# A change to a kernel

A Trainium2 kernel in raw Bass. Each change is traced through the code before it is run; then its result is given, and at the end why.

## The inputs

From the reference program:

~~~python
D_MODEL = 1024
BATCH = 1
SEQ = 512
DEPTH = 2
N_MEM = 256
N_EVEN = (DEPTH + 1) // 2
N_ODD = DEPTH // 2
ALPHA = (2.0 * DEPTH) ** 0.25
BETA = (8.0 * DEPTH) ** -0.25
LN_EPS = 1e-5
NEG = -1e30
POOL_WIDTH = D_MODEL // 2
POOL_WINDOWS = (2, 4, 8, 16)
POOL_GROUP = POOL_WIDTH // len(POOL_WINDOWS)
NSA_HEADS = 8
NSA_KV_HEADS = 2
NSA_HEAD_DIM = (D_MODEL // 2) // NSA_HEADS
NSA_GROUP = NSA_HEADS // NSA_KV_HEADS
CMP_BLOCK = 32
CMP_STRIDE = 16
SEL_BLOCK = 64
SEL_COUNT = 16
WINDOW = 512
Q_BLOCK = 128
N_BRANCH = 3
FORCE_SCORE = 1e4
ROPE_THETA = 500000.0
ROT_DIM = NSA_HEAD_DIM // 4
Q_WIDTH = NSA_HEADS * NSA_HEAD_DIM
KV_WIDTH = NSA_KV_HEADS * NSA_HEAD_DIM
GATE_WIDTH = NSA_HEADS * N_BRANCH
EVEN_SPLITS = (POOL_WIDTH, Q_WIDTH, GATE_WIDTH) + (KV_WIDTH,) * (2 * N_BRANCH)
EVEN_IN_WIDTH = sum(EVEN_SPLITS)
RNN_WIDTH = 1280
RNN_BLOCKS = 10
RNN_BLOCK_W = RNN_WIDTH // RNN_BLOCKS
CONV_WIDTH = 4
LRU_C = 8.0
X_HEADS = 4
X_HEAD_DIM = D_MODEL // X_HEADS
~~~

The reference program's inputs, by name, type and shape:

~~~text
x: float32 [1, 512, 1024]
mem: float32 [1, 256, 1024]
positions: int32 [1, 512]
e_w_in: float32 [1, 1024, 1816]
e_pool_w: float32 [1, 4, 128, 128]
e_pool_scale: float32 [1, 512]
e_cmp_pos_k: float32 [1, 32, 64]
e_cmp_pos_v: float32 [1, 32, 64]
e_cmp_wk: float32 [1, 2048, 64]
e_cmp_wv: float32 [1, 2048, 64]
e_w_out: float32 [1, 1024, 1024]
o_w_in: float32 [1, 1024, 2560]
o_conv_w: float32 [1, 4, 1280]
o_conv_b: float32 [1, 1280]
o_wa: float32 [1, 10, 128, 128]
o_ba: float32 [1, 1280]
o_wx: float32 [1, 10, 128, 128]
o_bx: float32 [1, 1280]
o_lambda: float32 [1, 1280]
o_w_out: float32 [1, 1280, 1024]
x_wq: float32 [2, 1024, 1024]
x_wkv: float32 [2, 1024, 2048]
x_wo: float32 [2, 1024, 1024]
f_w_up: float32 [2, 1024, 5632]
f_w_down: float32 [2, 2816, 1024]
ln_g: float32 [2, 3, 1024]
ln_b: float32 [2, 3, 1024]
~~~

## The kernel

This version passes the check below. Parts that the changes do not touch are left out, as marked.

~~~python
from contextlib import ExitStack
import numpy as np
import concourse.bass as bass
from concourse import mybir
F32 = mybir.dt.float32
F32R = mybir.dt.float32r
BF16 = mybir.dt.bfloat16
I32 = mybir.dt.int32
ALU = mybir.AluOpType
ACT = mybir.ActivationFunctionType
AX = mybir.AxisListType
P = 128
D = 1024
KT = D // P
SEQ = 512
TT = SEQ // P
MEM = 256
MT = MEM // P
DEPTH = 2
ALPHA = (2.0 * DEPTH) ** 0.25
EPS = 1e-5
NEG = -1e30
WINDOWS = (2, 4, 8, 16)
HEADS, KV_HEADS, HD = 8, 2, 64
GROUP = HEADS // KV_HEADS
GATES = HEADS * 3
CMP_BLOCK, CMP_STRIDE = 32, 16
NCMP = (SEQ - CMP_BLOCK) // CMP_STRIDE + 1
ROT = HD // 4
HALF = ROT // 2
RNN = 1280
RT = RNN // P
X_HEADS, X_HD = 4, D // 4
FFN = 2816
FT = FFN // P
PAD = 16
CONV = 4
COLS = 512
BANK = 512
RING = 4
C_ID = 0
C_CAUSAL = C_ID + P
C_PINV = C_CAUSAL + P
C_INVF = C_PINV + 4 * PAD
C_CMASK = C_INVF + HALF
C_ROWOK = C_CMASK + TT * 32
C_END = C_ROWOK + TT
V_POSK, V_POSV = 0, CMP_BLOCK
V_PSCALE = 2 * CMP_BLOCK
V_CONVW = V_PSCALE + 4
V_CONVB = V_CONVW + CONV * RT
V_BA = V_CONVB + RT
V_BX = V_BA + RT
V_LAM = V_BX + RT
V_END = V_LAM + RT
E_Q = 512
E_GATE = 1024
E_KV = E_GATE + GATES
E_KS = E_KV + 256
def shape_constants():
    c = np.zeros((P, C_END), np.float32)
    c[:, C_ID:C_ID + P] = np.eye(P)
    q, k = np.arange(P)[:, None], np.arange(P)[None, :]
    c[:, C_CAUSAL:C_CAUSAL + P] = np.where(k <= q, 0.0, NEG)
    for g, w in enumerate(WINDOWS):
        c[:, C_PINV + g * PAD:C_PINV + (g + 1) * PAD] = 1.0 / np.minimum(np.arange(PAD) + 1, w)
    c[:, C_INVF:C_INVF + HALF] = np.float32(500000.0) ** (-np.arange(HALF, dtype=np.float32) * np.float32(2.0) / np.float32(ROT))
    for t in range(TT):
        ends = np.arange(32) * CMP_STRIDE + CMP_BLOCK - 1
        tok = t * P + np.arange(P)
        c[:, C_CMASK + t * 32:C_CMASK + (t + 1) * 32] = np.where(ends[None, :] <= tok[:, None], 0.0, NEG)
        c[:, C_ROWOK + t] = tok >= CMP_BLOCK - 1
    return c
def plan_groups():
# ... lines 75 to 81 left out
    for l in range(DEPTH):
        if l:
            g += [("oin0", KT, 4, 0), ("oin1", KT, 4, 0), ("ra0", 0, 4, 0), ("ia0", 0, 4, 0)]
            g += [("oin2", KT, 4, 0), ("ra1", 0, 4, 0), ("ia1", 0, 4, 0)]
            g += [("oin3", KT, 4, 0), ("ra2", 0, 2, 0), ("ia2", 0, 2, 0), ("oin4", KT, 4, 0)]
            g += [("oout0", RT, 0, 4), ("oout1", RT, 0, 4)]
        g += [(f"ln{l}0_0", 0, 4, 4), (f"ln{l}0_1", 0, 4, 4)]
        g += [(f"q{l}_0", KT, 4, 0), (f"q{l}_1", KT, 4, 0), (f"xattn{l}", 0, 0, 0)]
# ... lines 90 to 100 left out
PLAN = plan_groups()
INDEX = {name: i for i, (name, _, _, _) in enumerate(PLAN)}
CHUNK0 = {name: sum(k for _, k, _, _ in PLAN[:i]) for name, i in INDEX.items()}
ACT_BEFORE = {name: sum(a for _, _, a, _ in PLAN[:i]) for name, i in INDEX.items()}
DVE_BEFORE = {name: sum(v for _, _, _, v in PLAN[:i]) for name, i in INDEX.items()}
ACT_AFTER = {name: ACT_BEFORE[name] + PLAN[i][2] for name, i in INDEX.items()}
DVE_AFTER = {name: DVE_BEFORE[name] + PLAN[i][3] for name, i in INDEX.items()}
RG_SETS = [(6, 4, "oin0", 0), (2, 4, "oin1", 0), (0, 2, "oin2", 2)]
GATE_SETS = [(8, 2, "oin2"), (4, 4, "oin3"), (0, 4, "oin4")]
Y_ORDER = [first + j for first, tiles, _ in GATE_SETS for j in range(tiles)]
OIN_COL = [2048, 1536, 1024, 512, 0]
BRANCHES = ("sel", "win", "cmp")
UNITS = [u for qb in range(TT) for u in
         [(qb, "cmp", 0, HEADS)] + [(qb, b, hh, 2) for b in ("sel", "win") for hh in range(0, HEADS, 2)]]
GATE_OF = {"cmp": 0, "sel": 1, "win": 2}
def unit_blocks(u):
    qb, b, _, heads = UNITS[u]
    return [(kb, r) for kb in range(1 if b == "cmp" else qb + 1) for r in range(heads)]
PT_BEFORE = [sum((len(unit_blocks(v)) + 3) // 4 for v in range(u)) for u in range(len(UNITS) + 1)]
def hybrid_trunk(nc, a, out):
    ctx = ExitStack()
    with ctx:
        def at(name, shape, dt, offset):
            return nc.alloc_sbuf_tensor_at(name, shape, dt, offset=offset)
        cur = [16512]
        def place(name, shape, dt):
            n = int(np.prod(shape[1:])) * mybir.dt.size(dt)
            o = cur[0]
            cur[0] += (n + 31) // 32 * 32
            return at(name, shape, dt, o), o
        x_res, _ = place("x_res", [P, TT, D], F32)
        fm_hi, _ = place("fm_hi", [P, KT, SEQ], F32R)
        fm_lo, _ = place("fm_lo", [P, KT, SEQ], F32R)
        w_raw, _ = place("w_raw", [P, RING, COLS], F32)
        w_hi, _ = place("w_hi", [P, RING, COLS], F32R)
        w_lo, _ = place("w_lo", [P, RING, COLS], F32R)
        k_mem, _ = place("k_mem", [P, KT, MEM], F32)
        v_mem, o_v = place("v_mem", [P, MT, D], F32)
# ... lines 139 to 160 left out
        G = cur[0]
# ... lines 162 to 196 left out
        R = m0
# ... lines 198 to 209 left out
        ps = ctx.enter_context(nc.psum_tensor("ps", [P, 8, BANK], F32))
        def sem(name):
            return ctx.enter_context(nc.semaphore(name))
        w_landed = [sem(f"w_landed{i}") for i in range(RING)]
        s_x = [sem(f"s_x{t}") for t in range(TT)]
        s_consts, s_mem, s_rows, s_pos = sem("s_consts"), sem("s_mem"), sem("s_rows"), sem("s_pos")
# ... lines 216 to 236 left out
        def chunk_sources():
            def rows(w, k, cols, n):
                return [(w[k * P:(k + 1) * P, cols:cols + n], 0, n)]
            for name, steps, _, _ in PLAN:
                for k in range(steps):
                    kind, n = name.split("_")[0], int(name.split("_")[1]) if "_" in name else 0
                    if name in ("ein0", "ein1"):
                        yield rows(a["e_w_in"][0], k, 512 * int(name[3]), 512)
                    elif name == "ein2":
                        yield rows(a["e_w_in"][0], k, E_KS, 512)
                    elif name == "ein3":
                        yield rows(a["e_w_in"][0], k, E_GATE, GATES + 256)
                    elif name[:4] == "eout":
                        yield rows(a["e_w_out"][0], k, 512 * int(name[4]), 512)
                    elif name[:4] == "oout":
                        yield rows(a["o_w_out"][0], Y_ORDER[k], 512 * int(name[4]), 512)
                    elif name[:3] == "oin":
                        yield rows(a["o_w_in"][0], k, OIN_COL[int(name[3])], 512)
                    elif kind[0] == "k":
                        yield rows(a["x_wkv"][int(kind[1])], k, 512 * n, 512)
                    elif kind[0] == "v":
                        yield rows(a["x_wkv"][int(kind[1])], k, D + 512 * n, 512)
                    elif kind[0] == "q":
                        yield rows(a["x_wq"][int(kind[1])], k, 512 * n, 512)
                    elif kind[:2] == "wo":
                        yield rows(a["x_wo"][int(kind[2])], k, 512 * n, 512)
                    elif kind[:2] == "dn":
                        yield rows(a["f_w_down"][int(kind[2])], k, 512 * n, 512)
                    else:
                        assert kind[:2] == "up", name
                        w = a["f_w_up"][int(kind[2])]
                        yield [(w[k * P:(k + 1) * P, 256 * n:256 * n + 256], 0, 256),
                               (w[k * P:(k + 1) * P, FFN + 256 * n:FFN + 256 * n + 256], 256, 256)]
        CHUNKS = list(chunk_sources())
        LANDS = [0] * RING
        LANDED = []
        for c, pieces in enumerate(CHUNKS):
            LANDS[c % RING] += 16 * len(pieces)
            LANDED.append(LANDS[c % RING])
        WIDTH = [sum(n for _, _, n in pieces) for pieces in CHUNKS]
        TURNED = {}
        for name, steps, na, nd in PLAN:
            if steps == 0 and "attn" not in name:
                TURNED[name] = len(TURNED) + 1
        @block.sync
        def _(sp):
# ... lines 283 to 301 left out
            def weights(first, last):
                for c in range(first, last):
                    if c >= RING:
                        sp.wait_ge(w_split, c - RING + 1)
                    for src, o, n in CHUNKS[c]:
                        sp.dma_start(w_raw[:, c % RING, o:o + n], src).then_inc(w_landed[c % RING], 16)
            def ln_params(l, i):
                sp.dma_start(ln_g[:, :], a["ln_g"][l, i].partition_broadcast(P)).then_inc(s_lnp, 16)
                sp.dma_start(ln_b[:, :], a["ln_b"][l, i].partition_broadcast(P)).then_inc(s_lnp, 16)
            weights(0, CHUNK0["ein1"])
            for half in (0, 1):
                for n, name in enumerate(("e_cmp_wk", "e_cmp_wv")):
# ... lines 314 to 316 left out
            ln_params(0, 0)
            weights(CHUNK0["ein1"], CHUNK0["k0_0"])
            sp.wait_ge(evac_d, DVE_AFTER["to"])
            sp.dma_start(mem_tok[:, :, :], a["mem"][0].rearrange("(t p) d -> p t d", p=P)).then_inc(s_mem, 16)
            weights(CHUNK0["k0_0"], CHUNK0["q0_1"])
            sp.wait_ge(x_ready, TT * 1)
            ln_params(0, 1)
            weights(CHUNK0["q0_1"], CHUNK0["up0_1"])
            sp.wait_ge(x_ready, TT * 2)
            ln_params(0, 2)
            weights(CHUNK0["up0_1"], CHUNK0["oin1"])
            sp.wait_ge(x_ready, TT * 3)
            sp.dma_start(w_gates[:, 0, :, :], a["o_wa"][0].rearrange("h i j -> i h j")).then_inc(s_wgates, 16)
            sp.dma_start(w_gates[:, 1, :, :], a["o_wx"][0].rearrange("h i j -> i h j")).then_inc(s_wgates, 16)
            sp.dma_start(posb[:, :], a["positions"][0].partition_broadcast(P)).then_inc(s_posb, 16)
            weights(CHUNK0["oin1"], CHUNK0["oout0"])
            sp.wait_ge(filled, TURNED["ia2"])
            ln_params(1, 0)
            weights(CHUNK0["oout0"], CHUNK0["q1_1"])
            sp.wait_ge(x_ready, TT * 4)
            ln_params(1, 1)
            weights(CHUNK0["q1_1"], CHUNK0["up1_1"])
            sp.wait_ge(x_ready, TT * 5)
            ln_params(1, 2)
            weights(CHUNK0["up1_1"], len(CHUNKS))
            for t in range(TT):
                sp.wait_ge(x_ready, TT * 5 + t + 1)
# ... lines 344 to 346 left out
        def _(pool):
            for c in range(len(CHUNKS)):
                s, n = c % RING, WIDTH[c]
                pool.wait_ge(w_rounded, c + 1)
                nc.gpsimd.tensor_tensor(w_lo[:, s, :n], w_raw[:, s, :n], w_hi[:, s, :n].bitcast(F32),
                                        ALU.subtract).then_inc(w_split, 1)
        def group_filled(eng, name):
            if PLAN[INDEX[name]][1]:
                eng.wait_ge(w_used, CHUNK0[name] + PLAN[INDEX[name]][1])
            else:
                eng.wait_ge(filled, TURNED[name])
        def probs_of(u, r):
            n = 32 if UNITS[u][1] == "cmp" else SEQ
            return probs[:, u % 2, r * n:(r + 1) * n]
        def bank(name, j):
            return ps[:, 4 * (INDEX[name] % 2) + j, :]
        def fm_target(tile_hi, name, j):
            t, k = 2 * int(name[-1] if name != "tm" else 0) + j // 2, 4 * (j % 2)
            return tile_hi[:, k:k + 4, t * P:(t + 1) * P]
        def quarter(p):
            return p.rearrange("p (k s) -> p k s", s=P)
        @block.tensor
        def _(pe):
            def begin(name):
                i = INDEX[name]
                if i >= 2:
                    before = PLAN[i - 2][0]
                    evacuated(before)
                return 4 * (i % 2)
            def evacuated(name):
                if ACT_AFTER[name]:
                    pe.wait_ge(evac_a, ACT_AFTER[name])
                if DVE_AFTER[name]:
                    pe.wait_ge(evac_d, DVE_AFTER[name])
            def passes(outp, k, steps, w, x, w_first):
                for n, (i, j) in enumerate(((0, 0), (0, 1), (1, 0))):
                    lhsT, rhs = (w[i], x[j]) if w_first else (x[j], w[i])
                    last = nc.tensor.matmul(outp, lhsT, rhs, start=(k == 0 and n == 0),
                                            stop=(k == steps - 1 and n == 2))
                return last
            def turn(out_, in_, n=P):
                return nc.tensor.transpose(out_, in_, ident[0:n, 0:n])
            def turn_tokens(name, tok, tiles):
                b0 = begin(name)
                for i, t in enumerate(tiles):
                    for k in range(KT):
                        last = turn(ps[:, b0 + 2 * i + k // 4, (k % 4) * P:(k % 4 + 1) * P], tok[:, t, k * P:(k + 1) * P])
                last.then_inc(filled, 1)
            fm = (fm_hi, fm_lo)
            mem = (mem_hi, mem_lo)
            def product(name, act, tokens, feature_major, col0=(0, P, 2 * P, 3 * P), ready=None, order=None):
                b0, steps = begin(name), PLAN[INDEX[name]][1]
                hi, lo = act
                for k in range(steps):
                    c = CHUNK0[name] + k
                    s, n = c % RING, WIDTH[c]
                    pe.wait_ge(w_split, c + 1)
                    if ready:
                        ready(k)
                    kk = order[k] if order else k
                    nb = len(col0) if feature_major else tokens // P
                    for j in range(nb):
                        if feature_major:
                            w = [w_[:, s, col0[j]:col0[j] + P] for w_ in (w_hi, w_lo)]
                            last = passes(ps[:, b0 + j, :tokens], k, steps, w, (hi[:, kk, :], lo[:, kk, :]), True)
                        else:
                            x = [x_[:, kk, j * P:(j + 1) * P] for x_ in (hi, lo)]
                            last = passes(ps[:, b0 + j, :n], k, steps, (w_hi[:, s, :n], w_lo[:, s, :n]), x, False)
# ... lines 415 to 473 left out
            def scores(u):
# ... lines 475 to 481 left out
                for hh in range(h0, h0 + heads):
                    half = slice((hh % 2) * HD, (hh % 2 + 1) * HD)
                    q, g, bank_ = qT[half, hh // 2, qb * P:(qb + 1) * P], hh // GROUP, b0 + hh % 2
                    if b == "cmp":
                        c0 = (hh // 2) * 32
                        last = nc.tensor.matmul(ps[:, bank_, c0:c0 + NCMP], q, kcT[half, g, :], start=False, stop=True,
                                                skip_group_check=True)
                    else:
                        n = (qb + 1) * P
                        nc.tensor.matmul(ps[:, bank_, :n], q, kT[half, BRANCHES.index(b), g, :n], start=True, stop=False,
# ... lines 492 to 495 left out
            def turn_probs(u):
                qb, b, h0, heads = UNITS[u]
                pe.wait_ge(exped, u + 1)
                blocks = unit_blocks(u)
                n = NCMP if b == "cmp" else P
                for j in range(0, len(blocks), 4):
                    i = PT_BEFORE[u] + j // 4
                    if i >= 2:
                        pe.wait_ge(pt_d, i - 1)
                    for jj, (kb, r) in enumerate(blocks[j:j + 4]):
                        p = probs_of(u, r)[:, kb * P:kb * P + n]
                        last = nc.tensor.matmul(ps[0:n, 4 + i % 2, jj * P:(jj + 1) * P], p, ident, start=True, stop=True,
                                                is_transpose=True if n == P else None)
                    last.then_inc(turned, 1)
            def weigh(u):
# ... lines 511 to 515 left out
                for r in range(heads):
                    g = (h0 + r) // GROUP
                    mine = [(i, kb) for i, (kb, rr) in enumerate(blocks) if rr == r]
                    for i, kb in mine:
                        if b == "cmp":
                            p, v = probsT[0:NCMP, u % 2, i, :], vc_tok[:, g * HD:(g + 1) * HD]
                        else:
                            c0 = 256 * BRANCHES.index(b) + P + g * HD
                            p, v = probsT[:, u % 2, i, :], kv_tok[:, kb, c0:c0 + HD]
# ... lines 525 to 534 left out
            pe.wait_ge(o_ready, len(UNITS) - TT)
            b0 = 4 * (INDEX["to"] % 2)
            for t in range(TT):
                for k in range(4):
                    last = turn(ps[:, b0 + t, k * P:(k + 1) * P], o_tok[:, t, k * P:(k + 1) * P])
            last.then_inc(filled, 1)
            product("eout0", fm, SEQ, False, ready=lambda k: evacuated(("mix", "to")[k // 4]) if k % 4 == 0 else None)
            product("eout1", fm, SEQ, False)
            pe.wait_ge(s_mem, 16)
# ... lines 544 to 549 left out
            for l in range(DEPTH):
                if l:
                    def recurrence_gates(n):
                        first, tiles, _, _ = RG_SETS[n]
                        pe.wait_ge(s_wgates, 32)
                        pe.wait_ge(conv_ready, sum(s[1] for s in RG_SETS[:n + 1]))
                        for i, kind in enumerate(("ra", "ia")):
                            b0 = begin(f"{kind}{n}")
                            for j in range(tiles):
                                last = nc.tensor.matmul(ps[:, b0 + j, :], w_gates[:, i, first + j, :], h[:, first + j, :],
                                                        start=True, stop=True)
                            last.then_inc(filled, 1)
                    product("oin0", fm, SEQ, True)
                    product("oin1", fm, SEQ, True)
                    recurrence_gates(0)
                    product("oin2", fm, SEQ, True)
                    recurrence_gates(1)
                    product("oin3", fm, SEQ, True)
                    recurrence_gates(2)
                    product("oin4", fm, SEQ, True)
                    for n in (0, 1):
                        product(f"oout{n}", (y_hi, y_lo), SEQ, False, order=Y_ORDER,
                                ready=None if n else lambda k: pe.wait_ge(y_ready, k + 1))
                def turn_normed(i):
                    for n in (0, 1):
                        pe.wait_ge(x_ready, TT * (3 * l + i) + 2 * n + 2)
                        turn_tokens(f"ln{l}{i}_{n}", x_res, (2 * n, 2 * n + 1))
                    evacuated(f"ln{l}{i}_1")
# ... lines 578 to 581 left out
                def x_scores(u):
                    v = l * TT + u
                    if u >= 2:
                        pe.wait_ge(x_exped, v - 1)
                    for r in range(X_HEADS):
                        for k in (0, 1):
                            last = nc.tensor.matmul(ps[:, 2 * (u % 2) + r // 2, (r % 2) * MEM:(r % 2 + 1) * MEM],
                                                    q_x[:, 2 * r + k, u * P:(u + 1) * P], k_mem[:, 2 * r + k, :],
                                                    start=(k == 0), stop=(k == 1))
                    last.then_inc(x_scored, 1)
# ... lines 592 to 600 left out
                    for m in range(MT):
                        for r in range(X_HEADS):
                            last = turn(ps[:, 4 + m, r * P:(r + 1) * P], px[:, u % 2, r, m * P:(m + 1) * P])
                        last.then_inc(x_turned, 1)
                pe.wait_ge(xpt_d, (l + 1) * TT)
                pe.wait_ge(xpt_a, (l + 1) * TT)
                for n in (0, 1):
                    b0 = 4 * (INDEX[f"xo{l}_{n}"] % 2)
                    for j in range(4):
                        r = 2 * n + j // 2
                        for m in range(MT):
                            c0 = r * X_HD + (j % 2) * P
                            last = nc.tensor.matmul(ps[:, b0 + j, :], v_mem[:, m, c0:c0 + P], pxT[:, m, r, :],
                                                    start=(m == 0), stop=(m == MT - 1))
                    last.then_inc(filled, 1)
                product(f"wo{l}_0", fm, SEQ, False, ready=lambda k: evacuated(f"xo{l}_{k // 4}") if k % 4 == 0 else None)
                product(f"wo{l}_1", fm, SEQ, False)
                if l == 0:
                    product("k1_0", mem, MEM, True)
                    product("k1_1", mem, MEM, True)
                turn_normed(1)
                for n in range(FT // 2):
                    product(f"up{l}_{n}", fm, SEQ, True)
                product(f"dn{l}_0", (g_hi, g_lo), SEQ, False, ready=lambda k: pe.wait_ge(g_ready, l * FT + k + 1))
                product(f"dn{l}_1", (g_hi, g_lo), SEQ, False)
                if l == 0:
                    product("v1_0", mem, MEM, False)
                    product("v1_1", mem, MEM, False)
                    turn_normed(2)
        @block.scalar
        def _(act):
            chain = [0]
            def settle(ins):
                chain[0] += 1
                ins.then_inc(a_chain, 1)
                act.wait_ge(a_chain, chain[0])
            rounded = [0]
            def round_weights(last):
                for c in range(rounded[0], min(last, len(CHUNKS))):
                    s, n = c % RING, WIDTH[c]
                    act.wait_ge(w_landed[s], LANDED[c])
                    if c >= RING:
                        act.wait_ge(w_used, c - RING + 1)
                    nc.scalar.activation(w_hi[:, s, :n], w_raw[:, s, :n], ACT.Copy).then_inc(w_rounded, 1)
                rounded[0] = max(rounded[0], last)
            def filled_by(name):
                round_weights(CHUNK0[name] + PLAN[INDEX[name]][1] + RING - 1)
                group_filled(act, name)
            def turn_evac(name, hi):
                filled_by(name)
                for j in range(4):
                    nc.scalar.activation(fm_target(hi, name, j), quarter(bank(name, j)), ACT.Copy).then_inc(evac_a, 1)
            turn_evac("x0", fm_hi)
            turn_evac("x1", fm_hi)
            filled_by("small")
            nc.scalar.activation(chan[:, :], bank("small", 0)[:, 0:V_END], ACT.Copy).then_inc(evac_a, 1)
            act.wait_ge(ang_ready, 1)
            nc.scalar.activation(trig[:, 1, :, :].rearrange("p t f -> p (t f)"), ang[:, 0, :], ACT.Sin).then_inc(trig_ready, 1)
            nc.scalar.activation(trig[:, 0, :, :].rearrange("p t f -> p (t f)"), ang[:, 1, :], ACT.Sin).then_inc(trig_ready, 1)
            act.wait_ge(sp_ready, 1)
            nc.scalar.activation(lru_c[:, 1, :], lru_c[:, 0, :], ACT.Exp).then_inc(sp_exp, 1)
            act.wait_ge(pads_ready, 1)
            filled_by("ein0")
            for j in range(4):
                nc.scalar.activation(pool_in[:, j, PAD:], bank("ein0", j), ACT.Copy).then_inc(evac_a, 1)
            filled_by("ein1")
            for j in range(4):
                nc.scalar.activation(q_tok[:, j, :], bank("ein1", j), ACT.Copy, scale=HD ** -0.5).then_inc(evac_a, 1)
            filled_by("ein2")
            for j in range(4):
                nc.scalar.activation(kv_tok[:, j, :], bank("ein2", j), ACT.Copy).then_inc(evac_a, 1)
            filled_by("ein3")
            nc.scalar.activation(gateT[:, :], bank("ein3", 0)[0:GATES, :], ACT.Sigmoid).then_inc(evac_a, 1)
            for n in (0, 1):
                nc.scalar.activation(raw_cmp[:, n, :], bank("ein3", 1 + n), ACT.Copy).then_inc(evac_a, 1)
            filled_by("mix")
            for j in range(4):
                nc.scalar.activation(fm_hi[:, j, :], bank("mix", j), ACT.Copy,
                                     scale=chan[:, V_PSCALE + j:V_PSCALE + j + 1]).then_inc(evac_a, 1)
            filled_by("tq")
            for j in range(4):
                nc.scalar.activation(qT[:, j, :], bank("tq", j), ACT.Copy).then_inc(evac_a, 1)
            filled_by("tk")
            for j in range(4):
                nc.scalar.activation(kT[:, j // 2, j % 2, :], bank("tk", j), ACT.Copy).then_inc(evac_a, 1)
            filled_by("cmp")
            b0 = 4 * (INDEX["cmp"] % 2)
            cmp_banks = ps[0:NCMP, b0:b0 + 2, :]
            nc.scalar.activation(kc_tok[:, :, :], cmp_banks[:, :, 0:HD], ACT.Copy).then_inc(evac_a, 1)
            nc.scalar.activation(vc_tok[:, :].rearrange("n (g d) -> n g d", d=HD), cmp_banks[:, :, HD:2 * HD], ACT.Copy).then_inc(evac_a, 1)
            nc.scalar.activation(gates[:, :, :].rearrange("p t c -> p (t c)"), bank("cmp", 2)[:, 0:TT * GATES], ACT.Copy).then_inc(evac_a, 1)
            filled_by("tkc")
            for g in range(KV_HEADS):
                nc.scalar.activation(kcT[:, g, :], bank("tkc", g)[:, 0:NCMP], ACT.Copy).then_inc(evac_a, 1)
            def exps(u):
                qb, b, h0, heads = UNITS[u]
                act.wait_ge(maxed, u + 1)
                for r in range(heads):
                    hh = h0 + r
                    n, c0 = (NCMP, (hh // 2) * 32) if b == "cmp" else ((qb + 1) * P, 0)
                    last = nc.scalar.activation(probs_of(u, r)[:, :n], ps[:, 2 * (u % 2) + hh % 2, c0:c0 + n], ACT.Exp,
                                                bias=negmax[:, u % 2, r:r + 1], accum_out=rowsum[:, u % 2, r:r + 1])
                last.then_inc(exped, 1)
            for u in range(len(UNITS)):
                if u >= 2:
                    act.wait_ge(summed, u - 1)
                exps(u)
            filled_by("to")
            for t in range(TT):
                nc.scalar.activation(fm_hi[:, 4:8, t * P:(t + 1) * P], quarter(bank("to", t)), ACT.Copy).then_inc(evac_a, 1)
            turn_evac("tm", mem_hi)
            def keys_evac(l):
                for n in (0, 1):
                    filled_by(f"k{l}_{n}")
                    for j in range(4):
                        nc.scalar.activation(k_mem[:, 4 * n + j, :], bank(f"k{l}_{n}", j)[:, :MEM], ACT.Copy).then_inc(evac_a, 1)
            def values_evac(l):
                for n in (0, 1):
                    filled_by(f"v{l}_{n}")
                    for m in range(MT):
                        nc.scalar.activation(v_mem[:, m, 512 * n:512 * (n + 1)], bank(f"v{l}_{n}", m), ACT.Copy).then_inc(evac_a, 1)
            def norm(l, i, spread):
                v = 3 * l + i
                last = (("eout1", "oout1")[l], f"wo{l}_1", f"dn{l}_1")[i]
                round_weights(CHUNK0[last] + PLAN[INDEX[last]][1] + RING - 1)
                if spread:
                    round_weights(rounded[0] + 5)
                act.wait_ge(ln_var, v + 1)
                nc.scalar.activation(lnc[:, 1, :], lnc[:, 0, :], ACT.Sqrt).then_inc(ln_sd, 1)
                if spread:
                    round_weights(rounded[0] + 1)
                act.wait_ge(ln_coef, v + 1)
                for t in range(TT):
                    if spread and t:
                        round_weights(rounded[0] + 1)
                    nc.scalar.activation(x_res[:, t, :], x_res[:, t, :], ACT.Identity, scale=lnc[:, 2, t:t + 1],
                                         bias=lnc[:, 3, t:t + 1]).then_inc(ln_norm, 1)
            def norm_turned(l, i):
                turn_evac(f"ln{l}{i}_0", fm_hi)
                turn_evac(f"ln{l}{i}_1", fm_hi)
            for l in range(DEPTH):
                if l:
                    gates_done = [0]
                    def gate_evac(n):
                        first, tiles, name = GATE_SETS[n]
                        if name != "oin2":
                            filled_by(name)
                        for j in range(tiles):
                            i = gates_done[0]
                            nc.scalar.activation(gg[:, :], bank(name, j), ACT.Gelu_apprx_tanh).then_inc(evac_a, 1)
                            act.wait_ge(gg_used, i + 1)
                            nc.scalar.activation(y_hi[:, first + j, :], h[:, first + j, :], ACT.Copy).then_inc(y_hi_ready, 1)
                            gates_done[0] += 1
                    def x_evac(n):
                        first, tiles, name, b = RG_SETS[n]
                        if n >= 2:
                            act.wait_ge(conv_ready, sum(s[1] for s in RG_SETS[:n - 1]))
                        act.wait_ge(pads_ready, 2)
                        filled_by(name)
                        for j in range(tiles):
                            nc.scalar.activation(x_pad[:, n % 2, j, CONV - 1:], bank(name, b + j), ACT.Copy).then_inc(evac_a, 1)
                    def lru(n):
                        first, tiles, _, _ = RG_SETS[n]
                        done = sum(s[1] for s in RG_SETS[:n])
                        if n:
                            act.wait_ge(h_ready, done)
                        filled_by(f"ra{n}")
                        for j in range(tiles):
                            nc.scalar.activation(ra[:, j, :], bank(f"ra{n}", j), ACT.Sigmoid,
                                                 bias=chan[:, V_BA + first + j:V_BA + first + j + 1]).then_inc(evac_a, 1)
                        filled_by(f"ia{n}")
                        for j in range(tiles):
                            nc.scalar.activation(ib[:, j, :], bank(f"ia{n}", j), ACT.Sigmoid,
                                                 bias=chan[:, V_BX + first + j:V_BX + first + j + 1]).then_inc(evac_a, 1)
                        act.wait_ge(evac_a, ACT_AFTER[f"ra{n}"])
                        act.wait_ge(lru_ready, 1)
                        for j in range(tiles):
                            last = nc.scalar.activation(tm[:, j, :], ra[:, j, :], ACT.Tanh, scale=lru_c[:, 0, first + j:first + j + 1])
                        settle(last)
                        for j in range(tiles):
                            nc.scalar.activation(ra[:, j, :], ra[:, j, :], ACT.Exp,
                                                 scale=lru_c[:, 1, first + j:first + j + 1]).then_inc(ta_ready, 1)
                        for j in range(tiles):
                            act.wait_ge(m2_ready, done + j + 1)
                            nc.scalar.activation(tm[:, j, :], tm[:, j, :], ACT.Sqrt).then_inc(mult_ready, 1)
                    x_evac(0)
                    x_evac(1)
                    lru(0)
                    filled_by("oin2")
                    gate_evac(0)
                    x_evac(2)
                    lru(1)
                    gate_evac(1)
                    lru(2)
                    gate_evac(2)
                norm(l, 0, l == 0)
                if l == 0:
                    keys_evac(0)
                    values_evac(0)
                norm_turned(l, 0)
                for n in (0, 1):
                    filled_by(f"q{l}_{n}")
                    for j in range(4):
                        nc.scalar.activation(q_x[:, 4 * n + j, :], bank(f"q{l}_{n}", j), ACT.Copy, scale=X_HD ** -0.5).then_inc(evac_a, 1)
                def x_exps(u):
                    v = l * TT + u
                    act.wait_ge(x_maxed, v + 1)
                    if u >= 2:
                        act.wait_ge(x_turned, MT * (v - 1))
                    for r in range(X_HEADS):
                        c0 = (r % 2) * MEM
                        last = nc.scalar.activation(px[:, u % 2, r, :], ps[:, 2 * (u % 2) + r // 2, c0:c0 + MEM], ACT.Exp,
                                                    bias=negmax[:, u % 2, r:r + 1], accum_out=rowsum[:, u % 2, r:r + 1])
                    last.then_inc(x_exped, 1)
                x_exps(0)
                for u in range(TT):
                    if u + 1 < TT:
                        x_exps(u + 1)
                    act.wait_ge(x_turned, MT * (l * TT + u) + 2)
                    nc.scalar.activation(pxT[:, 1, :, u * P:(u + 1) * P], quarter(ps[:, 5, :]), ACT.Copy).then_inc(xpt_a, 1)
                for n in (0, 1):
                    filled_by(f"xo{l}_{n}")
                    for j in range(4):
                        nc.scalar.activation(fm_hi[:, 4 * n + j, :], bank(f"xo{l}_{n}", j), ACT.Copy).then_inc(evac_a, 1)
                norm(l, 1, l == 0)
                if l == 0:
                    keys_evac(1)
                norm_turned(l, 1)
                for n in range(FT // 2):
                    name = f"up{l}_{n}"
                    filled_by(name)
                    for j in (0, 1):
                        if n:
                            act.wait_ge(evac_d, DVE_BEFORE[name] - 1 + j)
                        nc.scalar.activation(silu[:, j, :], bank(name, j), ACT.Silu).then_inc(evac_a, 1)
                    for j in (0, 1):
                        i = l * FT + 2 * n + j
                        act.wait_ge(evac_d, DVE_BEFORE[name] + j + 1)
                        nc.scalar.activation(g_hi[:, 2 * n + j, :], gf[:, j, :], ACT.Copy).then_inc(g_hi_ready, 1)
                norm(l, 2, l == 0)
# ... lines 841 to 844 left out
        def _(dve):
            chain = [0]
            def settle(ins):
                chain[0] += 1
                ins.then_inc(d_chain, 1)
                dve.wait_ge(d_chain, chain[0])
            def low_part(lo, full, hi, done):
                nc.vector.tensor_tensor(lo, full, hi.bitcast(F32), ALU.subtract).then_inc(done, 1)
            def turn_evac(name, hi, lo):
                for j in range(4):
                    dve.wait_ge(evac_a, ACT_BEFORE[name] + j + 1)
                    low_part(fm_target(lo, name, j), quarter(bank(name, j)), fm_target(hi, name, j), evac_d)
# ... lines 857 to 871 left out
            settle(nc.vector.tensor_scalar(ang[:, 1, :], ang[:, 0, :], 1.0 / (2.0 * np.pi), magic, ALU.mult, ALU.add))
            settle(nc.vector.tensor_scalar(ang[:, 1, :], ang[:, 1, :], magic, None, ALU.subtract))
            c1 = 6.28125
            c2 = float(np.float32(np.round((2 * np.pi - c1) * 2 ** 20) / 2 ** 20))
# ... lines 876 to 879 left out
            edge = 3.1415925
            settle(nc.vector.tensor_scalar(ang[:, 0, :], ang[:, 0, :], edge, -edge, ALU.min, ALU.max))
            settle(nc.vector.scalar_tensor_tensor(out=ang[:, 1, :], in0=ang[:, 0, :], scalar=-1.0, in1=ang[:, 0, :],
                                                  op0=ALU.mult, op1=ALU.max))
# ... lines 884 to 887 left out
            lam = chan[:, V_LAM:V_LAM + RT]
            settle(nc.vector.tensor_scalar(lru_c[:, 0, :], lam, -1.0, None, ALU.mult))
            nc.vector.tensor_tensor(lru_c[:, 0, :], lru_c[:, 0, :], lam, ALU.min).then_inc(sp_ready, 1)
            dve.wait_ge(sp_exp, 1)
            z, w = lru_c[:, 1, :], lru_c[:, 0, :]
            w2, acc = rot_tmp[:, 0, 0:RT], rot_tmp[:, 1, 0:RT]
            settle(nc.vector.tensor_scalar(w, z, 2.0, None, ALU.add))
            settle(nc.vector.reciprocal(w, w))
            settle(nc.vector.tensor_tensor(w, w, z, ALU.mult))
            settle(nc.vector.tensor_tensor(w2, w, w, ALU.mult))
            settle(nc.vector.tensor_scalar(acc, w2, 1.0 / 17, 1.0 / 15, ALU.mult, ALU.add))
            for n in (13, 11, 9, 7, 5, 3, 1):
                settle(nc.vector.tensor_tensor(acc, acc, w2, ALU.mult))
                settle(nc.vector.tensor_scalar(acc, acc, 1.0 / n, None, ALU.add))
            settle(nc.vector.scalar_tensor_tensor(out=acc, in0=acc, scalar=2.0, in1=w, op0=ALU.mult, op1=ALU.mult))
            settle(nc.vector.tensor_scalar(z, lam, -1.0, 0.0, ALU.mult, ALU.max))
            settle(nc.vector.tensor_tensor(acc, acc, z, ALU.add))
            nc.vector.tensor_scalar(lru_c[:, 0, :], acc, 8.0, None, ALU.mult)
            nc.vector.tensor_scalar(lru_c[:, 1, :], acc, -8.0, None, ALU.mult).then_inc(lru_ready, 1)
            dve.wait_ge(lru_ready, 1)
            for g, win in enumerate(WINDOWS):
# ... lines 909 to 920 left out
                dve.wait_ge(pooled_ready, g + 1)
            def rotate(x1, x2, cos, sin, tmp, done=None):
                t0, t1, t2 = tmp
                nc.vector.tensor_tensor(t0, x1, sin, ALU.mult)
                nc.vector.tensor_tensor(t1, x2, sin, ALU.mult)
                settle(nc.vector.tensor_tensor(t2, x1, cos, ALU.mult))
                settle(nc.vector.tensor_tensor(x2, x2, cos, ALU.mult))
                nc.vector.tensor_tensor(x1, t2, t1, ALU.subtract)
                last = nc.vector.tensor_tensor(x2, x2, t0, ALU.add)
                if done is None:
                    settle(last)
                else:
                    last.then_inc(done, 1)
            dve.wait_ge(trig_ready, 2)
            dve.wait_ge(evac_a, ACT_AFTER["ein1"])
            for t in range(TT):
                qh = q_tok[:, t, :].rearrange("p (h d) -> p h d", d=HD)
                tmp = [rot_tmp[:, i, t * 64:(t + 1) * 64].rearrange("p (h d) -> p h d", d=HALF) for i in range(3)]
                cs = [trig[:, i, t, :].unsqueeze(1).to_broadcast([P, HEADS, HALF]) for i in (0, 1)]
                rotate(qh[:, :, 0:HALF], qh[:, :, HALF:ROT], cs[0], cs[1], tmp, None if t < TT - 1 else q_ready)
            dve.wait_ge(evac_a, ACT_AFTER["ein2"])
            for b in (0, 1):
# ... lines 943 to 971 left out
            def row_max(u):
                qb, b, h0, heads = UNITS[u]
                dve.wait_ge(scored, u + 1)
                s = ps[:, 2 * (u % 2):2 * (u % 2) + 2, :]
                if b == "cmp":
                    s = s[:, :, 0:P].rearrange("p i (r n) -> p i r n", n=32)[:, :, :, 0:NCMP]
                    m = negmax[:, u % 2, :].rearrange("p (r i) -> p i r", i=2)
                else:
                    s, m = s[:, :, :(qb + 1) * P], negmax[:, u % 2, 0:2]
                nc.vector.tensor_reduce(m, s, AX.X, ALU.max, negate=True).then_inc(maxed, 1)
# ... lines 982 to 985 left out
            for u, (qb, b, h0, heads) in enumerate(UNITS):
                n = NCMP if b == "cmp" else P
                blocks = unit_blocks(u)
                for j in range(0, len(blocks), 4):
                    i, m = PT_BEFORE[u] + j // 4, min(4, len(blocks) - j)
                    dve.wait_ge(turned, i + 1)
                    nc.vector.tensor_copy(probsT[0:n, u % 2, j:j + m, :].rearrange("p b q -> p (b q)"),
# ... lines 993 to 1000 left out
                if b == "cmp":
                    settle(nc.vector.tensor_scalar(wt, wt, consts[:, C_ROWOK + qb:C_ROWOK + qb + 1], None, ALU.mult))
                dve.wait_ge(pv_done, u + 1)
                o = ps[:, 6 + u % 2, 0:heads * HD].rearrange("p (r d) -> p r d", d=HD)
                wb = wt.unsqueeze(2).to_broadcast([P, heads, HD])
                dst = o_tok[:, qb, h0 * HD:(h0 + heads) * HD]
                if b == "cmp":
                    nc.vector.tensor_tensor(dst.rearrange("p (r d) -> p r d", d=HD), o, wb, ALU.mult).then_inc(o_evac, 1)
                    dve.wait_ge(o_evac, u + 1)
                else:
                    nc.vector.tensor_tensor(o_tmp[:, :].rearrange("p (r d) -> p r d", d=HD), o, wb, ALU.mult).then_inc(o_evac, 1)
                    dve.wait_ge(o_evac, u + 1)
# ... lines 1013 to 1018 left out
            def residual(names):
                for n, name in enumerate(names):
                    group_filled(dve, name)
                    for t in range(TT):
                        xs = x_res[:, t, 512 * n:512 * (n + 1)]
                        nc.vector.scalar_tensor_tensor(out=xs, in0=xs, scalar=ALPHA, in1=bank(name, t), op0=ALU.mult,
                                                       op1=ALU.add).then_inc(evac_d, 1)
            def norm(l, i, names):
                v = 3 * l + i
                for t in range(TT):
                    for n in (0, 1):
                        dve.wait_ge(evac_d, DVE_BEFORE[names[n]] + t + 1)
                        last = nc.vector.bn_stats(stats[:, t, n, :], x_res[:, t, 512 * n:512 * (n + 1)])
                settle(last)
                for t in range(TT):
                    last = nc.vector.bn_aggr(mv[:, t, :], stats[:, t, :, :].rearrange("p a b -> p (a b)"))
                settle(last)
                nc.vector.tensor_scalar(lnc[:, 0, :], mv[:, :, 1], EPS, None, ALU.add).then_inc(ln_var, 1)
                dve.wait_ge(ln_sd, v + 1)
                settle(nc.vector.reciprocal(lnc[:, 2, :], lnc[:, 1, :]))
                nc.vector.scalar_tensor_tensor(out=lnc[:, 3, :], in0=mv[:, :, 0], scalar=-1.0, in1=lnc[:, 2, :],
                                               op0=ALU.mult, op1=ALU.mult).then_inc(ln_coef, 1)
                dve.wait_ge(s_lnp, 32 * (v + 1))
                for t in range(TT):
                    dve.wait_ge(ln_norm, TT * v + t + 1)
                    settle(nc.vector.tensor_tensor(x_res[:, t, :], x_res[:, t, :], ln_g[:, :], ALU.mult))
                    nc.vector.tensor_tensor(x_res[:, t, :], x_res[:, t, :], ln_b[:, :], ALU.add).then_inc(x_ready, 1)
                if (l, i) != (DEPTH - 1, 2):
                    turn_evac(f"ln{l}{i}_0", fm_hi, fm_lo)
                    turn_evac(f"ln{l}{i}_1", fm_hi, fm_lo)
            for l in range(DEPTH):
# ... lines 1050 to 1053 left out
                if l:
                    nc.vector.memset(x_pad[:, :, :, 0:CONV - 1].rearrange("p i j c -> p (i j) c"), 0.0).then_inc(pads_ready, 1)
                    dve.wait_ge(s_posb, 16)
                    settle(nc.vector.tensor_copy(keep[:, :], posb[:, :]))
                    settle(nc.vector.tensor_scalar(keep[:, :], keep[:, :], 0.0, None, ALU.not_equal))
                    def conv(n):
                        first, tiles, name, b = RG_SETS[n]
                        for j in range(tiles):
# ... lines 1062 to 1070 left out
                            ins.then_inc(conv_ready, 1)
                    def lru(n):
                        first, tiles, _, _ = RG_SETS[n]
                        done = sum(s[1] for s in RG_SETS[:n])
                        dve.wait_ge(evac_a, ACT_AFTER[f"ia{n}"])
                        for j in range(tiles):
                            dve.wait_ge(ta_ready, done + j + 1)
                            settle(nc.vector.tensor_tensor(ra[:, j, :], ra[:, j, :], keep[:, :], ALU.mult))
                            settle(nc.vector.tensor_tensor(gg[:, :], ra[:, j, :], ra[:, j, :], ALU.mult))
                            nc.vector.tensor_tensor(ib[:, j, :], ib[:, j, :], h[:, first + j, :], ALU.mult)
                            settle(nc.vector.scalar_tensor_tensor(out=tm[:, j, :], in0=keep[:, :], scalar=0.0, in1=tm[:, j, :],
                                                                  op0=ALU.is_equal, op1=ALU.max))
                            nc.vector.scalar_tensor_tensor(out=tm[:, j, :], in0=gg[:, :], scalar=1.0, in1=tm[:, j, :],
                                                           op0=ALU.add, op1=ALU.mult).then_inc(m2_ready, 1)
                            dve.wait_ge(m2_ready, done + j + 1)
                        for j in range(tiles):
                            dve.wait_ge(mult_ready, done + j + 1)
                            settle(nc.vector.tensor_tensor(ib[:, j, :], ib[:, j, :], tm[:, j, :], ALU.mult))
                            nc.vector.tensor_tensor_scan(h[:, first + j, :], ra[:, j, :], ib[:, j, :], 0.0,
                                                         ALU.mult, ALU.add).then_inc(h_ready, 1)
                        dve.wait_ge(h_ready, done + tiles)
                    gates_done = [0]
                    def outputs(n):
                        first, tiles, name = GATE_SETS[n]
                        for j in range(tiles):
                            i = gates_done[0]
                            dve.wait_ge(evac_a, ACT_BEFORE[name] + j + 1)
                            hj = h[:, first + j, :]
                            nc.vector.tensor_tensor(hj, hj, gg[:, :], ALU.mult).then_inc(gg_used, 1)
                            dve.wait_ge(y_hi_ready, i + 1)
                            low_part(y_lo[:, first + j, :], hj, y_hi[:, first + j, :], y_ready)
                            gates_done[0] += 1
                    conv(0)
                    conv(1)
                    lru(0)
                    outputs(0)
                    conv(2)
                    lru(1)
                    outputs(1)
                    lru(2)
                    outputs(2)
                    residual(("oout0", "oout1"))
                    norm(1, 0, ("oout0", "oout1"))
                def x_max(u):
                    dve.wait_ge(x_scored, l * TT + u + 1)
                    s = ps[:, 2 * (u % 2):2 * (u % 2) + 2, :].rearrange("p b (h m) -> p (b h) m", m=MEM)
                    nc.vector.tensor_reduce(negmax[:, u % 2, 0:X_HEADS], s, AX.X, ALU.max, negate=True).then_inc(x_maxed, 1)
# ... lines 1118 to 1138 left out
                for n in range(FT // 2):
                    name = f"up{l}_{n}"
                    group_filled(dve, name)
                    for j in (0, 1):
                        i = l * FT + 2 * n + j
# ... lines 1144 to 1154 left out
INPUTS = ["x", "mem", "positions", "e_w_in", "e_pool_w", "e_pool_scale", "e_cmp_pos_k", "e_cmp_pos_v", "e_cmp_wk",
          "e_cmp_wv", "e_w_out", "o_w_in", "o_conv_w", "o_conv_b", "o_wa", "o_ba", "o_wx", "o_bx", "o_lambda",
          "o_w_out", "x_wq", "x_wkv", "x_wo", "f_w_up", "f_w_down", "ln_g", "ln_b"]
def kernel(**inputs):
# ... lines 1159 to 1162 left out
    for name in INPUTS + ["consts"]:
        v = shape_constants() if name == "consts" else np.ascontiguousarray(inputs[name])
        arrays[f"in_{name}"] = v
        aps[name] = nc.dram_tensor(f"in_{name}", v.shape, mybir.dt.from_np(v.dtype), kind="ExternalInput").ap()
    out = nc.dram_tensor("out_x", (1, SEQ, D), F32, kind="ExternalOutput").ap()
# ... lines 1168 to 1171 left out
~~~

## The check

Each version is built for the chip and then run in the instruction-level simulator with its race detector on. The run must end, and the outputs must be finite and agree with the reference within bounds. A version can fail by a data race, a semaphore race, a deadlock, NaN or inf, wrong values, a read of memory that it has not written, or a refusal by the build. The simulator fills memory that was never written with NaN and refuses most reads of bytes that still belong to an earlier tile. The race detector takes semaphore waits and drains, with what follows from them, as order. Queue order serves between TensorE's matmuls and transposes, except in the row-tile case below; on another engine it does not order a compute instruction's write after an earlier compute instruction's read, whatever the distance. It also counts as data races, when nothing orders them, two engines on one PSUM bank and 32-partition quadrant, reads included; two matmuls from different row tiles of one tiling mode into one bank and quadrant; and two Pool instructions in which different Q7 cores both read or both write the same 16 partitions, the cores being counted from each operand's start partition. A wait on an engine's compute instruction covers its earlier compute instructions. Most reads of SBUF or PSUM bytes last written under another tensor's name are refused, padding included.

## Change 1, to the kernel above

~~~diff
--- before.py
+++ after.py
@@ -643,6 +643,9 @@
                         act.wait_ge(w_used, c - RING + 1)
                     nc.scalar.activation(w_hi[:, s, :n], w_raw[:, s, :n], ACT.Copy).then_inc(w_rounded, 1)
                 rounded[0] = max(rounded[0], last)
+            def round_on(n, name, step=None):
+                limit = CHUNK0[name] + (PLAN[INDEX[name]][1] if step is None else step) + RING - 1
+                round_weights(min(rounded[0] + n, limit))
             def filled_by(name):
                 round_weights(CHUNK0[name] + PLAN[INDEX[name]][1] + RING - 1)
                 group_filled(act, name)
@@ -741,7 +744,7 @@
             for l in range(DEPTH):
                 if l:
                     gates_done = [0]
-                    def gate_evac(n):
+                    def gate_evac(n, meanwhile):
                         first, tiles, name = GATE_SETS[n]
                         if name != "oin2":
                             filled_by(name)
@@ -751,6 +754,10 @@
                             act.wait_ge(gg_used, i + 1)
                             nc.scalar.activation(y_hi[:, first + j, :], h[:, first + j, :], ACT.Copy).then_inc(y_hi_ready, 1)
                             gates_done[0] += 1
+                            if n == 2:
+                                round_on(1, "oout0", i)
+                            elif j % 2:
+                                round_on(1, meanwhile)
                     def x_evac(n):
                         first, tiles, name, b = RG_SETS[n]
                         if n >= 2:
@@ -759,7 +766,7 @@
                         filled_by(name)
                         for j in range(tiles):
                             nc.scalar.activation(x_pad[:, n % 2, j, CONV - 1:], bank(name, b + j), ACT.Copy).then_inc(evac_a, 1)
-                    def lru(n):
+                    def lru(n, meanwhile):
                         first, tiles, _, _ = RG_SETS[n]
                         done = sum(s[1] for s in RG_SETS[:n])
                         if n:
@@ -768,31 +775,35 @@
                         for j in range(tiles):
                             nc.scalar.activation(ra[:, j, :], bank(f"ra{n}", j), ACT.Sigmoid,
                                                  bias=chan[:, V_BA + first + j:V_BA + first + j + 1]).then_inc(evac_a, 1)
-                        filled_by(f"ia{n}")
+                        round_on(1, meanwhile)
+                        group_filled(act, f"ia{n}")
                         for j in range(tiles):
                             nc.scalar.activation(ib[:, j, :], bank(f"ia{n}", j), ACT.Sigmoid,
                                                  bias=chan[:, V_BX + first + j:V_BX + first + j + 1]).then_inc(evac_a, 1)
+                        round_on(1, meanwhile)
                         act.wait_ge(evac_a, ACT_AFTER[f"ra{n}"])
                         act.wait_ge(lru_ready, 1)
                         for j in range(tiles):
                             last = nc.scalar.activation(tm[:, j, :], ra[:, j, :], ACT.Tanh, scale=lru_c[:, 0, first + j:first + j + 1])
                         settle(last)
+                        round_on(1, meanwhile)
                         for j in range(tiles):
                             nc.scalar.activation(ra[:, j, :], ra[:, j, :], ACT.Exp,
                                                  scale=lru_c[:, 1, first + j:first + j + 1]).then_inc(ta_ready, 1)
                         for j in range(tiles):
+                            round_on(1 + (j == 0), meanwhile)
                             act.wait_ge(m2_ready, done + j + 1)
                             nc.scalar.activation(tm[:, j, :], tm[:, j, :], ACT.Sqrt).then_inc(mult_ready, 1)
                     x_evac(0)
                     x_evac(1)
-                    lru(0)
+                    lru(0, "oin2")
                     filled_by("oin2")
-                    gate_evac(0)
+                    gate_evac(0, "ia1")
                     x_evac(2)
-                    lru(1)
-                    gate_evac(1)
-                    lru(2)
-                    gate_evac(2)
+                    lru(1, "oin3")
+                    gate_evac(1, "ia2")
+                    lru(2, "oin4")
+                    gate_evac(2, "oout0")
                 norm(l, 0, l == 0)
                 if l == 0:
                     keys_evac(0)
~~~

### Trace

1. The hunks in order.
 - a: `round_on(n, name, step=None)` is new. It calls `round_weights` with `rounded[0] + n` capped at a limit, so it touches w_raw, w_hi, w_landed, w_used and w_rounded.
 - b: `gate_evac` takes `meanwhile`.
 - c: after each gate tile it calls `round_on`, on every tile when n is 2, else on odd j.
 - d: `lru` takes `meanwhile`.
 - e: in `lru`, `filled_by(f"ia{n}")` becomes `group_filled`; `round_on` follows the ra sigmoids, the ia sigmoids and the tanh, and precedes each `m2_ready` wait.
 - f: the calls pass "oin2", "ia1", "oin3", "ia2", "oin4", "oout0".

2. Chunk numbers. With B = `CHUNK0["oin0"]`, the printed plan lines give oin0 B..B+7, oin1 B+8..B+15, oin2 B+16..B+23, oin3 B+24..B+31, oin4 B+32..B+39, oout0 B+40..B+49, oout1 B+50..B+59. The ra/ia groups have no chunks: ra0, ia0 sit at B+16, ra1, ia1 at B+24, ra2, ia2 at B+32. Group order is oin0, oin1, ra0, ia0, oin2, ra1, ia1, oin3, ra2, ia2, oin4, oout0, oout1; `begin` waits for the evacuation of the group two earlier.

3. The waits that a rounding adds. Chunk c needs `w_landed[s]` and `act.wait_ge(w_used, c - RING + 1)`, so the PE must have used chunk c-4. The PE must therefore reach that chunk without needing ScalarE work placed later. The landing needs `sp.wait_ge(w_split, c - RING + 1)`, that is, the split of c-4, which is implied by its use.

4. Hunk e, n=0 (4 tiles). `x_evac(1)` ran `filled_by("oin1")`, so rounded is B+19. `filled_by("ra0")` has limit B+16+0+3 = B+19 and adds none. The removed rounding for ia0 also had limit B+19, so nothing is lost; its `filled` wait stays through `group_filled`.
 After the ra0 evacuation: chunk B+19, which needs B+15, the end of oin1. The PE does oin1 before the gates, so this closes.
 After ia0: chunk B+20 needs B+16, oin2's first step. Is oin2 able to start? Its `begin` waits for ra0, whose 4 increments precede in the same stream, and the PE's ia0 matmuls wait only for oin1's evacuation and `conv_ready`. B+16 was rounded long before. It starts.

5. Same call, the rest. The tanh is followed by chunk B+21 (needs B+17). At j=0 come B+22 and B+23 (need B+18, B+19), j=1 B+24 (needs B+20), j=2 B+25, j=3 B+26 (needs B+22). Each needed chunk was rounded at least four earlier. The count is 19+1+1+1+2+1+1+1 = 27, exactly the limit B+16+8+3. None of these PE steps needs `m2_ready` or `mult_ready`, so DVE, which has received all `ta_ready`, is not part of a cycle.

6. `gate_evac(0, "ia1")`: at j=1 the limit is B+24+0+3 = B+27 and rounded is B+27; the range is empty and `max` keeps the value. `x_evac(2)` then evacuates oin2's banks 2 and 3, as before.

7. n=1, also 4 tiles. `filled_by("ra1")` adds none. After ra1: B+27 needs B+23, oin2's last. After ia1: B+28 needs B+24. oin3's `begin` waits for ra1 (done); the PE's ia1 before it waits for oin2's four evacuations, done in `gate_evac(0)` and `x_evac(2)`. The rest reaches B+34, which needs B+30; rounded ends at 35, the limit. `filled_by("oin3")` has the same limit. `gate_evac(1, "ia2")` has limit B+32+3 = B+35, so it adds nothing.

8. n=2, 2 tiles. After ra2: B+35 needs B+31. After ia2: B+36 needs B+32; oin4's `begin` waits for ra2 (done), and ia2's waits for oin3, evacuated in `gate_evac(1)`. Then B+37, then B+38 and B+39, and at j=1 B+40.
 Does B+40 land? It is the first chunk after SP's `sp.wait_ge(filled, TURNED["ia2"])`. ScalarE has itself already waited for that same `filled` value in `group_filled(act, "ia2")`, so SP passes. The chunk then needs the split of B+36, rounded two calls earlier. It also needs PE use of B+36, which follows. Rounded is B+41.

9. `gate_evac(2, "oout0")`. `filled_by("oin4")` rounds B+41, B+42 and waits for w_used B+40. Here `i` runs 6..9 (2+4 gates earlier), taken before the increment. Limits are B+49..B+52, above the reached values. i=6: chunk B+43 needs B+39, used. i=7: B+44 needs B+40, the first step of oout0. Its `begin` waits for ia2 (done) and its `ready` for `y_ready` 1. i=8 and 9: B+45, B+46 need `y_ready` 2 and 3. Six y tiles were delivered or are being delivered by DVE from copies already issued, so no later ScalarE tile is needed. Rounded is B+47. `norm(1, 0, False)` rounds on to B+63; oout1's `begin` waits for oin4, evacuated by then.

10. Could a rounding overwrite w_hi while it is read? The PE's use of c-4 is waited for, and that use itself waited for `w_split`, so Pool's read of the slot is finished too. w_rounded and w_split remain in chunk order, because `rounded[0]` only rises; Pool's `w_rounded, c + 1` keeps its meaning.

11. PSUM while the PE runs ahead. oin2 uses ra0's half, oin3 ra1's, oin4 ra2's, oout0 ia2's; the other half is what ScalarE may still be reading. The halves differ by `4 * (i % 2)`, and the PSUM page's collision rule concerns one bank and quadrant. No bank is shared without the `begin` wait.

12. Could an inserted copy break gg, ra, tm or ib? The copies name only w_raw and w_hi. The `settle` after the tanh still precedes the Exp over ra, `evac_a` is still waited for before the tanh, and `gg_used` still precedes each y_hi copy. Operands are the same SBUF activation as before.

13. Left-out conv supplies `conv_ready`; its order on DVE is printed (conv(2) before lru(1)) and unchanged. Weighing: no fault was found. The riskiest access is chunk B+40, rounded within `lru(2)` across SP's wait; it closes by `group_filled(act, f"ia{n}")`, which already required the same value. The forecast is that the run ends with right values.

Verdict before the run: it passes the check (chance of passing: 95 in 100).

### Result

The version passed the check.

## Why change 1 passed

A near version deadlocked:

~~~text
DeadlockException: Deadlock detected!
simulate(): machine quiescent with 18 timeline(s) still parked — deadlock:
  core 0 I-11733: parked on SemWait { wait: SyncWait { sync_type: semaphore, id: 120, ant_name: Some("w_used"), wait_mode: sem_ge_imm, wait_value: Some(309), wait_reg: None }, receive_overhead_ns: 8 }
  core 0 I-13964: parked on SemWait { wait: SyncWait { sync_type: semaphore, id: 122, ant_name: Some("evac_a"), wait_mode: sem_ge_imm, wait_value: Some(171), wait_reg: None }, receive_overhead_ns: 11 }
[cut]
~~~

From that version to this one:

~~~diff
--- before.py
+++ after.py
@@ -799,8 +799,8 @@
                     lru(0, "oin2")
                     filled_by("oin2")
-                    gate_evac(0, "oin3")
+                    gate_evac(0, "ia1")
                     x_evac(2)
                     lru(1, "oin3")
-                    gate_evac(1, "oin4")
+                    gate_evac(1, "ia2")
                     lru(2, "oin4")
                     gate_evac(2, "oout0")
~~~

The place most easily broken is `gate_evac(1, ...)`. Chunk c waits in `act.wait_ge(w_used, c - RING + 1)` on ScalarE's only queue, so the PE must reach chunk c-4 without needing ScalarE work issued later. This rule comes from the code.

With B the first oin0 chunk, `rounded[0]` is B+35 there. `gate_evac(1, "ia2")` caps at B+32+0+3 = B+35, so nothing more is rounded. Chunk B+36, which needs oin4's first step, comes in `lru(2, "oin4")`, after the ra2 sigmoids have been issued.

The near version's "oin4" lifted that cap to B+43. At j=1 it rounds B+35, harmlessly: `filled_by("oin3")` had already waited for B+32 uses. At j=3 it rounds B+36 and waits for B+33 uses. oin4's `begin` waits for ra2's evacuation, which stands later in ScalarE's queue, in `lru(2, ...)`. That is a cycle.

The message fits: `w_used` 309 is B+33 if B is 276, as the printed products sum to (some plan lines are left out). The `evac_a` 171 wait fits DVE's `dve.wait_ge(evac_a, ACT_AFTER[f"ia{n}"])` in `lru(2)`: ScalarE's evacuations sum to 171 through ia2, if the left-out v1 and last turned norm of layer 0 add 4 and 8. The PE's wait for ra2 would then be for 169, which is not among the lines shown; the message names no engine. The other changed line, "oin3", traces as harmless: it moves B+27 into `gate_evac(0, ...)`, where oin2 is already used up, and puts the roundings in `lru(1, ...)` one chunk ahead, where B+28 still follows the ra1 sigmoids that oin3's `begin` waits for. That variant alone was not run.

On a chip. No chip run of this version is shown, and a pass in the simulator leaves that open.

The trace in hindsight. The forecast was right. Step 3 states the deciding rule, and steps 7 and 8 apply it: `gate_evac(1, "ia2")` adds nothing, and B+36 waits until ra2 is evacuated.

Step 4 is false in "wait only for oin1's evacuation and `conv_ready`": `recurrence_gates` also has `pe.wait_ge(s_wgates, 32)`. That wait was already passed before ra0, so the conclusion stands.

Step 8 is false in "rounded two calls earlier": B+36 is rounded after ia2, followed by the calls for B+37, for B+38 and B+39, and for B+40, so it is three calls earlier.

The pass settles, in the simulator, the doubt over B+40 across SP's `filled` wait. Step 13 rested on the left-out body of conv only for `conv_ready`.

To carry over. When weight roundings are hoisted between evacuations on one in-order engine, check for each chunk c that the PE can use chunk c-RING with only the evacuations already issued, `begin`'s wait on the group two earlier included.
